# A change to a kernel

A Trainium2 kernel in Tile. Each change is traced through the code before it is run; then its result is given, and at the end why.

## The inputs

From the reference program:

~~~python
D_MODEL = 1024
BATCH = 1
SEQ = 256
DEPTH = 2
MEM_TOKENS = 256
M_HEADS = 4
M_WIDTH = D_MODEL // 2
M_DV = M_WIDTH // M_HEADS
M_DQK = M_DV // 2
M_QK_WIDTH = M_HEADS * M_DQK
M_CONV = 4
M_CHUNK = 64
F_HEADS = 8
F_WIDTH = D_MODEL // 2
F_DH = F_WIDTH // F_HEADS
F_BLOCK = 128
R_HEADS = 8
R_WIDTH = D_MODEL // 2
R_DH = R_WIDTH // R_HEADS
R_LORA_W = 64
R_LORA_A = 64
R_LORA_V = 32
R_LORA_G = 128
R_GN_EPS = 64e-5
N_BRANCH = 3
X_HEADS = 4
X_DH = D_MODEL // X_HEADS
D_FF_DENSE = 128 * ((8 * D_MODEL // 3 + 127) // 128)
N_EXPERTS = 8
TOP_K = 2
D_FF_EXPERT = 7 * D_MODEL // 2
DEEPNORM_ALPHA = (2.0 * DEPTH) ** 0.25
DEEPNORM_BETA = (8.0 * DEPTH) ** -0.25
LN_EPS = 1e-5
HEAD_NORM_EPS = 1e-6
kernel_name = 'hybrid_mlstm_fox_rwkv7_moe_deepnorm'
~~~

The reference program's inputs, by name, type and shape:

~~~text
x: float32 [1, 256, 1024]
mem: float32 [1, 256, 1024]
mem_ln_g: float32 [1024]
mem_ln_b: float32 [1024]
w_in_0: float32 [1024, 7952]
b_in_0: float32 [7952]
m_conv_0: float32 [4, 512]
m_norm_0: float32 [512]
m_up_0: float32 [512, 1024]
f_up_0: float32 [512, 1024]
r_mu_0: float32 [1792]
r_wbias_0: float32 [512]
r_wB_0: float32 [64, 512]
r_abias_0: float32 [512]
r_aB_0: float32 [64, 512]
r_gB_0: float32 [128, 512]
r_kk_0: float32 [512]
r_ka_0: float32 [512]
r_rk_0: float32 [512]
r_ln_g_0: float32 [512]
r_ln_b_0: float32 [512]
r_up_0: float32 [512, 1024]
w_out_0: float32 [1024, 1024]
ln1_g_0: float32 [1024]
ln1_b_0: float32 [1024]
x_wq_0: float32 [1024, 1024]
x_wkv_0: float32 [1024, 2048]
x_wo_0: float32 [1024, 1024]
ln2_g_0: float32 [1024]
ln2_b_0: float32 [1024]
ff_wgu_0: float32 [1024, 5632]
ff_wd_0: float32 [2816, 1024]
ln3_g_0: float32 [1024]
ln3_b_0: float32 [1024]
w_in_1: float32 [1024, 7984]
b_in_1: float32 [7984]
m_conv_1: float32 [4, 512]
m_norm_1: float32 [512]
m_up_1: float32 [512, 1024]
f_up_1: float32 [512, 1024]
r_mu_1: float32 [1824]
r_wbias_1: float32 [512]
r_wB_1: float32 [64, 512]
r_abias_1: float32 [512]
r_aB_1: float32 [64, 512]
r_vbias_1: float32 [512]
r_vB_1: float32 [32, 512]
r_gB_1: float32 [128, 512]
r_kk_1: float32 [512]
r_ka_1: float32 [512]
r_rk_1: float32 [512]
r_ln_g_1: float32 [512]
r_ln_b_1: float32 [512]
r_up_1: float32 [512, 1024]
w_out_1: float32 [1024, 1024]
ln1_g_1: float32 [1024]
ln1_b_1: float32 [1024]
x_wq_1: float32 [1024, 1024]
x_wkv_1: float32 [1024, 2048]
x_wo_1: float32 [1024, 1024]
ln2_g_1: float32 [1024]
ln2_b_1: float32 [1024]
ex_router_1: float32 [1024, 8]
ex_router_b_1: float32 [8]
ex_wgu_1: float32 [8, 1024, 7168]
ex_wd_1: float32 [8, 3584, 1024]
ln3_g_1: float32 [1024]
ln3_b_1: float32 [1024]
~~~

## The kernel

This version passes the check below. Parts that the changes do not touch are left out, as marked.

~~~python
import math
from contextlib import ExitStack
import numpy as np
import concourse.bass as bass
import concourse.tile as tile
from concourse import mybir
F32 = mybir.dt.float32
F32R = mybir.dt.float32r
BF = mybir.dt.bfloat16
U8 = mybir.dt.uint8
U32 = mybir.dt.uint32
AF = mybir.ActivationFunctionType
OP = mybir.AluOpType
AX = mybir.AxisListType
PSUM = bass.MemoryType.PSUM
P = 128
D = 1024
S = 256
KD = D // P
RW = 512
DFF = 2816
KF = DFF // P
NE = 8
DFE = 3584
KE = DFE // P
GE = DFE // 512
ALPHA = (2.0 * 2) ** 0.25
LN_EPS = 1e-5
HN_EPS = 1e-6
GN_EPS = 64e-5
DECAY = math.exp(-0.5)
NEG = -30000.0
def in_layout(l):
    cols = [('m_qk', 512), ('m_v', 512), ('m_o', 512), ('m_i', 4), ('m_f', 4), ('f_q', 512), ('f_k', 512),
            ('f_v', 512), ('f_f', 8), ('gate', 3072), ('r_r', 512), ('r_k', 512), ('r_v', 512), ('r_w', 64),
            ('r_a', 64), ('r_g', 128)]
    if l:
        cols.append(('r_vres', 32))
    out, s = {}, 0
    for n, w in cols:
        out[n] = (s, s + w)
        s += w
    return out
def small_tile(get, like):
    z = [np.zeros(like + (n,), np.float32) for n in (32, 28, 28, 24)]
    v = get('r_vres') if get('r_vres') is not None else z[0]
    return np.concatenate([v, get('m_i'), z[1], get('m_f'), z[2], get('f_f'), z[3]], axis=-1)
# ... lines 48 to 54 stand in the diff
    for o in ORDER:
        if o[0] == 'p':
            out += [f'r_{t}{o[1]}' for t in 'rkv']
        elif o == 'm':
            out += [f'm_qk{j}' for j in range(4)]
        elif o == 'f':
            out += [f'f_{t}{j}' for t in 'qk' for j in range(4)]
    return out
FM_TILES = fm_order()
MIXED = ['A', 'B', 'C'] + [f'r_{t}{j}' for j in range(4) for t in 'rkv']
def fm_tile(name, get, like):
    if name == 'A':
        return np.concatenate([get('r_w'), get('r_a')], axis=-1)
    if name == 'B':
        return get('r_g')
    if name == 'C':
        return small_tile(get, like)
    j = int(name[-1])
    return get(name[:-1])[..., j * P:(j + 1) * P]
def chunked(w, n):
    k, c = w.shape
    return np.ascontiguousarray(w.reshape(k // P, P, c // n, n).transpose(2, 1, 0, 3)).reshape(c // n, P, -1)
def row_chunked(w, r):
    k, c = w.shape
    return np.ascontiguousarray(w.reshape(k // (r * P), r, P, c).transpose(0, 2, 1, 3)).reshape(k // (r * P), P, -1)
VEC_SPEC = {}
# ... lines 81 to 96 left out
def pack(inputs):
# ... lines 98 to 106 left out
    for l in range(2):
# ... lines 108 to 112 left out
        def gb(n):
# ... lines 114 to 123 left out
        A[f'b_tm_{l}'] = np.concatenate([gb('m_v'), gb('m_o'), gb('f_v')]).reshape(1, -1)
        for t in FM_TILES:
            put(f'b.{t}.{l}', fm_tile(t, gb, ()))
        put(f'b.gate.{l}', gb('gate'))
# ... lines 128 to 151 left out
    A['router'] = np.ascontiguousarray(I['ex_router_1'].reshape(KD, P, NE).transpose(1, 0, 2))
    A['router_b'] = I['ex_router_b_1'].reshape(1, NE)
    A['ex_wgu'] = np.ascontiguousarray(
        I['ex_wgu_1'].reshape(NE, 4, 2, P, 2 * GE, 512).transpose(0, 4, 1, 3, 2, 5)).reshape(NE, 2 * GE, 4, P, 1024)
# ... lines 156 to 160 left out
def constants():
    r, c = np.arange(P)[:, None], np.arange(P)[None, :]
    parts = [('ident', r == c), ('strict', c > r)]
    for v in range(4, 7):
        parts.append((f'lvl{v}', ((r >> (v + 1)) == (c >> (v + 1))) & ((r >> v) % 2 == 1) & ((c >> v) % 2 == 0)))
    parts.append(('m16', (r // 16) == (c // 16)))
    parts.append(('ndel', -1.0 * ((r % 16) == np.arange(16)[None, :])))
    parts.append(('blk', (r // 64) == (c // 64)))
    parts.append(('hsel', (r // 64) == np.arange(2)[None, :]))
    parts.append(('selc', -1.0 * (r == 32 + np.arange(4)[None, :])))
    parts.append(('self', -8.0 * (r == 96 + np.arange(8)[None, :])))
    parts += [('incl', c >= r), ('negst', NEG * (c < r)), ('negts', NEG * (c > r))]
    n, out = 0, []
    for name, a in parts:
        CST[name] = (n, a.shape[1])
        n += a.shape[1]
        out.append(a.astype(np.float32))
    return np.concatenate(out, axis=1)
class Model:
    def __init__(self, ctx, tc, A, out, dbg=None):
        self.ctx, self.tc, self.nc, self.A, self.out, self.dbg = ctx, tc, tc.nc, A, out, dbg or {}
# ... lines 182 to 186 left out
    def setup(self, ip):
        nc, tc, ctx, A = self.nc, self.tc, self.ctx, self.A
        self.cp = ctx.enter_context(tc.tile_pool(name="const", bufs=1))
        self.xp = ctx.enter_context(tc.tile_pool(name="resid", bufs=1))
        self.stat = ctx.enter_context(tc.tile_pool(name="stat", bufs=4))
        constants()
        ncst, nall = CST['incl'][0], CST['negts'][0] + P
        self.ident = self.cp.tile([P, P], F32, name="ident")
# ... lines 195 to 197 left out
        nc.scalar.dma_start(self.ident, A['cst'][:, :P])
# ... lines 199 to 214 left out
        nc.vector.tensor_copy(self.identb, self.ident)
# ... lines 216 to 228 left out
        self.zeros = zero.to_broadcast([P, S])
# ... lines 230 to 235 left out
    def chunk(self, src, kt, n):
        nc, e = self.nc, kt * n
        pool, nraw = self._turn(0)
        raw = pool.tile([P, 1024], F32, name="raw", tag="raw", bufs=nraw)
        pool, nparts = self._turn(1)
        hi = pool.tile([P, 1024], F32R, name="whi", tag="whi", bufs=nparts)
        lo = pool.tile([P, 1024], F32R, name="wlo", tag="wlo", bufs=nparts)
        nc.sync.dma_start(raw[:, :e], src)
        nc.scalar.copy(hi[:, :e], raw[:, :e])
        eng = nc.gpsimd if self.aside and self.aside.pop(0) else nc.vector
        eng.tensor_tensor(lo[:, :e], raw[:, :e], hi[:, :e].bitcast(F32), op=OP.subtract)
        f = lambda t: t[:, :e].rearrange("p (k n) -> p k n", k=kt)
        return f(hi), f(lo)
    def stream(self, ctx, raw, parts, side="left"):
        pool = ctx.enter_context(self.tc.tile_pool(name=f"stream_{side}", bufs=1, side=side, reuse_waits="tile"))
        self.ring(ctx, [pool, raw], [pool, parts])
    def ring(self, ctx, *slots):
        self.rings.append(slots)
        self.used.update({id(r): [self.count] * r[1] for r in slots})
        ctx.callback(lambda: self.rings.remove(slots))
# ... lines 256 to 260 left out
    def psum(self, ctx, side="left", **banks):
        for n in 'grapyto':
            setattr(self, n + 'p', ctx.enter_context(self.tc.tile_pool(
                name="ps_" + n, bufs=banks[n], space=PSUM, side=side, reuse_waits="tile")) if n in banks else None)
    def mm3(self, ps, wh, wl, xh, xl, kt, w_stat, wsl, xsl, first=True, last=True):
        nc = self.nc
        n = 0
        for k in range(kt):
            for a, b in ((wh, xh), (wh, xl), (wl, xh)):
                w, x = a[:, k, wsl], b[:, k, xsl]
                l, r = (w, x) if w_stat else (x, w)
                nc.tensor.matmul(ps, l, r, start=first and n == 0, stop=last and n == 3 * kt - 1)
                n += 1
    def split(self, hi, lo, src):
        self.nc.scalar.copy(hi, src)
        self.nc.vector.tensor_tensor(lo, src, hi.bitcast(F32), op=OP.subtract)
    def to_fm(self, pp, xt, xh, xl, tt, h):
        nc = self.nc
        ps = pp.tile([P, 4, P], F32, name="tp", tag="t")
        for k in range(4):
            nc.tensor.transpose(ps[:, k], xt[:, (4 * h + k) * P:(4 * h + k + 1) * P], self.ident)
        o = (slice(None), slice(4 * h, 4 * h + 4), slice(tt * P, (tt + 1) * P))
        self.split(xh[o], xl[o], ps)
    def load_ln(self, name):
        t = self.rs.tile([P, 2, D], F32, name="lngb")
        self.nc.scalar.dma_start(t, self.A[name].to_broadcast([P, 2, D]))
# ... lines 287 to 300 left out
    def layer_norm(self, r, out, gb, half=None, then=None):
        nc = self.nc
        mean, rstd = self.moments(r, half)
        for h in range(2):
            s = slice(h * 512, (h + 1) * 512)
            nc.vector.scalar_tensor_tensor(out[:, s], r[:, s], mean, gb[0][:, s], op0=OP.subtract, op1=OP.mult)
            nc.vector.scalar_tensor_tensor(out[:, s], out[:, s], rstd, gb[1][:, s], op0=OP.mult, op1=OP.add)
            if then:
                then(h)
    def residual(self, tt, ps, gb, xh, xl):
        nc, xt = self.nc, self.xt
        r = self.rs.tile([P, D], F32, name="lnr", bufs=2)
        def add(h):
            s = slice(h * 512, (h + 1) * 512)
            nc.vector.scalar_tensor_tensor(r[:, s], xt[:, tt, s], ALPHA, ps[h], op0=OP.mult, op1=OP.add)
        self.layer_norm(r, xt[:, tt], gb, add, lambda h: self.to_fm(self.tp, xt[:, tt], xh, xl, tt, h))
    def out_proj(self, W, xs, tail, lname, xh, xl, done=None):
        gb = self.load_ln(lname)
        n = W.shape[0]
        ps = [[self.op.tile([P, 512], F32, name="ops", tag="o") for h in range(2)] for tt in range(2)]
        def part(k, w, tt, h):
            self.mm3(ps[tt][h], *w, *xs(k), 1, False, slice(h * 512, (h + 1) * 512), slice(tt * P, (tt + 1) * P),
                     first=k == 0, last=k == n - 1)
        for k in range(n - tail):
            w = self.chunk(W[k], 1, D)
            for tt in range(2):
                for h in range(2):
                    part(k, w, tt, h)
        ws = [self.chunk(W[k], 1, D) for k in range(n - tail, n)]
        self.aside = [False] * (7 - tail) + [True] * ASIDE
        for tt in range(2):
            for h in range(2):
                for i, w in enumerate(ws):
                    part(n - tail + i, w, tt, h)
            self.residual(tt, ps[tt], gb, xh, xl)
            if done:
                done(tt)
    def attention(self, l, xh, xl, v_first, lc):
        tc, nc, A = self.tc, self.nc, self.A
        with ExitStack() as ctx:
            hp = ctx.enter_context(tc.tile_pool(name="mx_h", bufs=1, reuse_waits="tile"))
            self.acc = hp.tile([P, KD, S], F32, name="acc")
            with ExitStack() as c2:
                self.psum(c2, g=2, r=2, a=2, p=1, y=1)
                self.tp = self.ap
                self.wk = wk = c2.enter_context(tc.tile_pool(name="mx_w", bufs=1, reuse_waits="tile"))
                self._mixer_heads(l, xh, xl, v_first)
            self.dump(f'merged{l}', self.acc)
            self.rs = lc.enter_context(tc.tile_pool(name="xres", bufs=1, side="right", reuse_waits="tile"))
            self.stream(lc, 4, 4, side="right")
            with ExitStack() as c2:
                self.psum(c2, g=2, t=2, o=4)
                wk = c2.enter_context(tc.tile_pool(name="x_w", bufs=1, reuse_waits="tile"))
                self.xt = self.rs.tile([P, 2, D], F32, name="xt")
                for tt in range(2):
                    nc.scalar.dma_start(self.xt[:, tt], (self.xd if l else A['x'])[:, tt])
                mh = wk.tile([P, KD, S], F32R, name="mgh", tag="oh")
                ml = wk.tile([P, KD, S], F32R, name="mgl", tag="ol")
                for q in range(4):
                    o = (slice(None), slice(2 * q, 2 * q + 2))
                    nc.scalar.activation(mh[o], self.acc[o], AF.Copy, scale=0.5)
                    nc.vector.scalar_tensor_tensor(ml[o], self.acc[o], 0.5, mh[o].bitcast(F32), op0=OP.mult,
                                                   op1=OP.subtract)
                memp = (ctx if l else lc).enter_context(tc.tile_pool(name="mem", bufs=1, side="right", reuse_waits="tile"))
                self.mem = [memp.tile([P, KD, S], F32R, name=f"mem{i}") for i in range(2)]
                vt = wk.tile([P, 2, D], F32, name="vt")
                kT = wk.tile([P, KD, S], F32, name="kT")
                nc.scalar.dma_start(kT, self.memT)
                for q in range(4):
                    o = (slice(None), slice(2 * q, 2 * q + 2))
                    self.split(*[m[o] for m in self.mem], kT[o])
# ... lines 372 to 385 left out
    def _mixer_heads(self, l, xh, xl, v_first):
        nc, wk, gp = self.nc, self.wk, self.gp
        A = self.A
        full = slice(0, S)
        def fm(*names):
            for i, t in enumerate(names):
                if i % 2 == 0:
                    ps = gp.tile([P, 2, S], F32, name="fps", tag="g")
                w = self.chunk(A[f'w_fm_{l}'][FM_TILES.index(t)], KD, P)
                self.mm3(ps[:, i % 2], *w, xh, xl, KD, True, slice(0, P), full)
                yield i, t, ps[:, i % 2]
        def tm(n):
            ps = [gp.tile([P, RW], F32, name="fps", tag="g") for _ in range(2)]
            for q in range(4):
                w = self.chunk(A[f'w_tm_{l}'][n, q], 2, RW)
                k = slice(2 * q, 2 * q + 2)
                for tt in range(2):
                    self.mm3(ps[tt], *w, xh[:, k], xl[:, k], 2, False, slice(0, RW), slice(tt * P, (tt + 1) * P),
                             first=q == 0, last=q == 3)
# ... lines 405 to 409 left out
        def bias_tm(i):
            t = wk.tile([P, RW], F32, name="b_tm", bufs=1)
            nc.scalar.dma_start(t, A[f'b_tm_{l}'][:, i * RW:(i + 1) * RW].to_broadcast([P, RW]))
            return t
        self.grams = []
        for i in range(8):
            g = wk.tile([P, 512], F32, name=f"gram{i}")
            nc.gpsimd.memset(g, 0.0)
            self.grams.append(g)
        mm = wk.tile([P, 3, S], F32, name="mm")
        for i, t, ps in fm(*'ABC'):
# ... lines 421 to 488 left out
        for o in ORDER:
# ... lines 490 to 508 left out
            else:
                if j == 2:
                    rh, rl = self._heads_out()
                    for i in range(4):
                        self.split(rh[:, i], rl[:, i], yf[i])
# ... lines 514 to 519 left out
                merged.append(j)
    def _gate_rows(self, l, pc):
        nc, wk = self.nc, self.wk
        lo = slice(64, 128)
        t = wk.tile([P, 3, S], F32, name="lsg", tag="rx", bufs=4)
        nc.vector.scalar_tensor_tensor(t[lo, 0], pc[lo], -1.0, pc[lo], op0=OP.mult, op1=OP.max)
        nc.scalar.activation(t[lo, 1], t[lo, 0], AF.Exp, scale=-1.0)
        nc.scalar.activation(t[lo, 2], t[lo, 1], AF.Ln, bias=1.0)
        nc.vector.scalar_tensor_tensor(t[lo, 0], pc[lo], 0.0, t[lo, 2], op0=OP.min, op1=OP.subtract)
# ... lines 529 to 531 left out
        nc.vector.tensor_tensor_scan(q[lo], t[lo, 0], self.zeros[lo], 0.0, op0=OP.add, op1=OP.add)
        nc.scalar.copy(t[lo, 1], t[lo, 0])
        nc.scalar.copy(t[64:68, 1], pc[32:36])
        nc.vector.tensor_tensor(q[0:4], t[64:68, 1], q[64:68], op=OP.subtract)
        nc.vector.tensor_tensor_scan(q[32:36], q[0:4], self.zeros[0:4], 0.0, op0=OP.max, op1=OP.max)
        ps = self.tp.tile([P, 2, P], F32, name="tp", tag="a")
        for tt in range(2):
            nc.tensor.transpose(ps[:, tt], q[:, tt * P:(tt + 1) * P], self.ident)
        self.qc = wk.tile([P, 2, P], F32, name="gcol")
        nc.scalar.copy(self.qc, ps)
# ... lines 542 to 546 left out
    def _bcast(self, name, h):
        return self.c(name)[:, h:h + 1].to_broadcast([P, P])
    def _mlstm(self, l, qk, v1, mo, mh, ml):
        nc, wk = self.nc, self.wk
        num = wk.tile([P, 2, 4, P + 1], F32, name="mnum", tag="w4", bufs=4)
        for h in range(4):
            j, r = h // 2, slice((h % 2) * 64, (h % 2) * 64 + 64)
# ... lines 554 to 567 left out
            nm = self.ap.tile([P, 2, P + 1], F32, name="mnm", tag="a")
            nc.tensor.matmul(nm[:, 0], w[:, 0:128], v1[:, 0, h], start=True, stop=True)
            nc.tensor.matmul(nm[:, 1], w[:, 128:256], v1[:, 0, h], start=True, stop=False)
            nc.tensor.matmul(nm[:, 1], w[:, 256:384], v1[:, 1, h], start=False, stop=True)
            nc.scalar.copy(num[:, :, h], nm)
# ... lines 573 to 592 left out
        for tt in range(2):
            m4 = mo[:, tt].rearrange("p (h d) -> p h d", h=4)
            nc.vector.scalar_tensor_tensor(m4, m4, 1.0, num[:, tt, :, 0:P], op0=OP.add, op1=OP.mult)
        for k in range(4):
            ps = self.tp.tile([P, 2, P], F32, name="tp", tag="a")
            for tt in range(2):
                nc.tensor.transpose(ps[:, tt], mo[:, tt, k * P:(k + 1) * P], self.ident)
# ... lines 600 to 603 left out
    def _fox(self, l, fq, fk, fv, fh, fl):
        nc, wk = self.nc, self.wk
        for j in range(4):
            pts = []
            for hh in range(2):
                h = 2 * j + hh
                r = slice(hh * 64, hh * 64 + 64)
# ... lines 611 to 631 left out
                pt = self.ap.tile([P, 384], F32, name="fpt", tag="a")
                for i in range(3):
                    nc.tensor.transpose(pt[:, i * P:(i + 1) * P], p[:, i * P:(i + 1) * P], self.ident)
                ptb = wk.tile([P, 384], F32, name="fptb", bufs=2)
                nc.scalar.copy(ptb, pt)
                pts.append(ptb)
            ot = self.ap.tile([P, S], F32, name="fot", tag="a")
            for hh in range(2):
                r, d = slice(hh * 64, hh * 64 + 64), slice(j * P + hh * 64, j * P + hh * 64 + 64)
                nc.tensor.matmul(ot[r, :], fv[:, 0, d], pts[hh][:, 0:256], start=True, stop=False)
                nc.tensor.matmul(ot[r, 128:256], fv[:, 1, d], pts[hh][:, 256:384], start=False, stop=True)
            self.split(fh[:, j], fl[:, j], ot)
    def _rwkv_pre(self, l, j, x, v_first):
        nc, wk, pp = self.nc, self.wk, self.pp
        vec, ident = self.v, self.ident
        cols = slice(j * P, (j + 1) * P)
# ... lines 648 to 677 left out
        for tt in range(2):
# ... lines 679 to 682 left out
        nc.vector.tensor_copy(sq.rearrange("p (a b) -> p a b", b=64),
                              ss[:, 4:8].rearrange("p (a b) -> p a b", b=1).to_broadcast([P, 4, 64]))
        for tt in range(2):
            s = slice(tt * P, (tt + 1) * P)
            nc.tensor.transpose(sp[:, 256 + tt * P:256 + (tt + 1) * P], sq[:, s], ident)
        kk = kr
        nc.vector.tensor_tensor(kk, kr, sp[:, 256:512], op=OP.mult)
# ... lines 690 to 694 left out
        nc.vector.tensor_tensor(a, kk, a, op=OP.mult)
        bon = wk.tile([P, S], F32, name="bon", tag="bon", bufs=4)
        nc.vector.scalar_tensor_tensor(bon, r, vec(f'r_rk.{l}', j), k, op0=OP.mult, op1=OP.mult)
        bp = pp.tile([P, S], F32, name="rbp", tag="p")
        nc.tensor.matmul(bp, self.c('blk'), bon, start=True, stop=True)
        nc.vector.tensor_tensor(bon, bp, v, op=OP.mult)
# ... lines 701 to 704 left out
        for c in range(2):
            s = slice(c * P, (c + 1) * P)
# ... lines 707 to 716 left out
        nc.vector.tensor_tensor(KR[:, :, 0], h3(kk), L[:, :, 0:P], op=OP.mult)
# ... lines 718 to 721 left out
        for c in range(2):
            nc.tensor.transpose(vp[:, c], v[:, c * P:(c + 1) * P], ident)
            nc.tensor.transpose(vp[:, 2 + c], BX[:, 0, c], ident)
        vt = wk.tile([P, 4, P], F32, name="vt", tag="vt", bufs=4)
        nc.scalar.copy(vt, vp)
        return KR, BX, vt, bon, lm
    def _rwkv_chain(self, l, pairs, yfull):
        nc, wk, rp = self.nc, self.wk, self.rp
        vec, ident = self.v, self.ident
        n = 4 * len(pairs)
        M = []
        for j, (KR, BX, vt, bon, lm) in pairs:
            for hh in range(2):
                q = slice(hh * 64, hh * 64 + 64)
                for c in range(2):
# ... lines 737 to 743 left out
                    M.append(m.rearrange("p (a b) -> p a b", a=4))
# ... lines 745 to 755 left out
        nc.gpsimd.tensor_scalar(z, self.c('ndel')[:, None, :].to_broadcast([P, n, 16]), -1.0, None, op0=OP.mult)
        for t in range(15):
# ... lines 758 to 761 left out
            nc.gpsimd.tensor_tensor(zt[:, :, :w], z[:, :, t:t + 1].to_broadcast([P, n, w]), bb[:, :, t + 1:], op=OP.mult)
            nc.gpsimd.tensor_tensor(z[:, :, t + 1:], z[:, :, t + 1:], zt[:, :, :w], op=OP.subtract)
        for i in range(n):
            nc.gpsimd.tensor_tensor(ZX[:, i, 0].rearrange("p (b c) -> p b c", b=8),
                                    z[:, i, None, :].to_broadcast([P, 8, 16]),
                                    m16.rearrange("p (b c) -> p b c", b=8), op=OP.mult)
        for g in range(0, n, 4):
            zp = rp.tile([P, 4, P], F32, name="rzz", tag="r")
            for i in range(4):
                nc.tensor.transpose(zp[:, i], ZX[:, g + i, 0], ident)
            nc.scalar.copy(ZX[:, g:g + 4, 1], zp)
        for lv in range(4, 7):
            for g in range(0, n, 4):
# ... lines 775 to 777 left out
                nc.vector.tensor_tensor(WT[:, g:g + 4], wp, self.c(f'lvl{lv}')[:, None, :].to_broadcast([P, 4, P]),
# ... lines 779 to 796 left out
        heads = [slice(0, 64), slice(64, 128)]
        for c in range(2):
            ups = []
            for p, (j, (KR, BX, vt, bon, lm)) in enumerate(pairs):
                up = rp.tile([P, 2, P], F32, name="ru", tag="r")
                ups.append(up)
                if c:
                    nc.tensor.matmul(up[:, 0], KR[:, 1, 0], stt[:, p], start=True, stop=False)
                for hh, o in enumerate(heads):
                    nc.tensor.matmul(up[:, 0, o], M[4 * p + 2 * hh + c][:, 2], vt[:, c, o], start=c == 0,
                                     stop=c == 0 or hh == 1)
                nc.scalar.copy(rr[:, p, c], up[:, 0])
            for p in range(np_):
                for hh, o in enumerate(heads):
                    nc.tensor.matmul(ups[p][:, 1, o], ZX[:, 4 * p + 2 * hh + c, 0], rr[:, p, c, o], start=True, stop=True)
                nc.scalar.activation(un[:, p, c], ups[p][:, 1], AF.Copy, scale=-1.0)
            for p, (j, (KR, BX, vt, bon, lm)) in enumerate(pairs):
                if c == 0:
# ... lines 815 to 817 left out
                    nc.vector.scalar_tensor_tensor(stt[:, p], s1, lm[:, 3:4], self.c('blk'), op0=OP.mult, op1=OP.mult)
                if c:
                    nc.tensor.matmul(yp[:, p, 1], KR[:, 1, 1], stt[:, p], start=True, stop=False)
                for hh, o in enumerate(heads):
# ... lines 822 to 824 left out
        for p, (j, (KR, BX, vt, bon, lm)) in enumerate(pairs):
            cols = slice(j * P, (j + 1) * P)
# ... lines 827 to 835 left out
            for i in range(4):
                o = slice((i % 2) * 64, (i % 2) * 64 + 64)
# ... lines 838 to 840 left out
            for c in range(2):
                nc.tensor.transpose(yt[:, 0, c * P:(c + 1) * P], yn[:, c], ident)
# ... lines 843 to 846 left out
    def _gates(self, l, xh, xl, b):
        nc, gp = self.nc, self.gp
        out = []
        for c in range(4):
            gps = gp.tile([P, 2, S], F32, name="fps", tag="g")
            if c % 2 == 0:
                th = self.wk.tile([P, 4, S], F32, name="gth", tag="w4", bufs=4)
            for i in range(2):
                w = self.chunk(self.A[f'w_gate_{l}'][8 * b + 2 * c + i], KD, P)
                self.mm3(gps[:, i], *w, xh, xl, KD, True, slice(0, P), slice(0, S))
                out.append(th[:, c % 2 * 2 + i])
# ... lines 858 to 860 left out
    def _merge(self, l, first, uname, gates, hh, hl):
        nc, gp = self.nc, self.gp
        for c in range(4):
            ups = gp.tile([P, 2, S], F32, name="ups", tag="g")
            u = self.chunk(self.A[f'{uname}_{l}'][c], 4, 256)
            for i in range(2):
                self.mm3(ups[:, i], *u, hh, hl, 4, True, slice(i * P, (i + 1) * P), slice(0, S))
            for i in range(2):
                n = 2 * c + i
                th, acc = gates[n], self.acc[:, n]
                if first:
                    nc.vector.scalar_tensor_tensor(acc, th, 1.0, ups[:, i], op0=OP.add, op1=OP.mult)
                else:
                    nc.vector.scalar_tensor_tensor(th, th, 1.0, ups[:, i], op0=OP.add, op1=OP.mult)
                    nc.gpsimd.tensor_tensor(acc, acc, th, op=OP.add)
    def memory(self):
        nc, A, wk = self.nc, self.A, self.wk
        r = wk.tile([P, 2, D], F32, name="mem", tag="ZX", bufs=1)
        for tt in range(2):
# ... lines 880 to 882 left out
        for h in range(2):
            mt = wk.tile([P, 4, S], F32, name="memT", tag="WT", bufs=1)
            for q in range(2):
                ps = self.tp.tile([P, 2, S], F32, name="mtp", tag="a")
                for i in range(2):
                    k = 4 * h + 2 * q + i
                    for tt in range(2):
                        nc.tensor.transpose(ps[:, i, tt * P:(tt + 1) * P], r[:, tt, k * P:(k + 1) * P], self.ident)
# ... lines 891 to 893 left out
    def keys(self, l, c, kT):
        ps = self.gp.tile([P, 2, S], F32, name="xps", tag="g")
        for i in range(2):
            w = self.chunk(self.A[f'x_wk_{l}'][2 * c + i], KD, P)
            self.mm3(ps[:, i], *w, *self.mem, KD, True, slice(0, P), slice(0, S))
            self.nc.scalar.copy(kT[:, i], ps[:, i])
# ... lines 900 to 904 left out
    def values(self, l, n, vt):
        ps = [self.gp.tile([P, 512], F32, name="xps", tag="g") for _ in range(2)]
        mh, ml = self.mem
        for q in range(4):
            w = self.chunk(self.A[f'x_wv_{l}'][n, q], 2, 512)
            k = slice(2 * q, 2 * q + 2)
            for tt in range(2):
                self.mm3(ps[tt], *w, mh[:, k], ml[:, k], 2, False, slice(0, 512), slice(tt * P, (tt + 1) * P),
                         first=q == 0, last=q == 3)
        for tt in range(2):
            self.nc.scalar.copy(vt[:, tt, n * 512:(n + 1) * 512], ps[tt])
    def cross(self, l, wk, xh, xl, vt, kT):
        nc, A, gp, op = self.nc, self.A, self.gp, self.op
        full = slice(0, S)
# ... lines 919 to 925 left out
        oh = wk.tile([P, KD, S], F32R, name="oh", tag="oh")
        ol = wk.tile([P, KD, S], F32R, name="ol", tag="ol")
        def attend(h, p):
            pt = self.tp.tile([P, 2, S], F32, name="xpt", tag="t")
            for mt in range(2):
                for tt in range(2):
                    nc.tensor.transpose(pt[:, mt, tt * P:(tt + 1) * P], p[:, tt, mt * P:(mt + 1) * P], self.ident)
            ptb = wk.tile([P, 2, S], F32, name="xptb", bufs=2)
            nc.scalar.copy(ptb, pt)
            po = gp.tile([P, 2, S], F32, name="xo", tag="g")
            for i in range(2):
                o = slice(h * 256 + i * P, h * 256 + (i + 1) * P)
                for mt in range(2):
                    nc.tensor.matmul(po[:, i], vt[:, mt, o], ptb[:, mt], start=mt == 0, stop=mt == 1)
            self.split(oh[:, 2 * h:2 * h + 2], ol[:, 2 * h:2 * h + 2], po)
        ps_ = []
        for h in range(4):
            ps = gp.tile([P, 2, S], F32, name="xps", tag="g")
            qT = wk.tile([P, 2, S], F32, name="qT", bufs=2)
            for i in range(2):
                w = self.chunk(A[f'x_wq_{l}'][2 * h + i], KD, P)
                self.mm3(ps[:, i], *w, xh, xl, KD, True, slice(0, P), full)
                nc.scalar.copy(qT[:, i], ps[:, i])
# ... lines 949 to 964 left out
            ps_.append(p)
# ... lines 966 to 976 left out
    def dense(self, l, xh, xl):
        tc, nc, A = self.tc, self.nc, self.A
        full = slice(0, S)
        with ExitStack() as ctx:
            self.psum(ctx, g=3, t=1, o=4)
            gp = self.gp
            wk = ctx.enter_context(tc.tile_pool(name="d_w", bufs=1, reuse_waits="tile"))
            hh = wk.tile([P, KF, S], F32R, name="hh")
            hl = wk.tile([P, KF, S], F32R, name="hl")
            for c in range(KF // 2):
                gps = gp.tile([P, 2, S], F32, name="dps", tag="g")
                ups = gp.tile([P, 2, S], F32, name="dps", tag="g")
                for ps, o in ((gps, 0), (ups, KF)):
                    for i in range(2):
                        w = self.chunk(A['ff_wgu_0'][o + 2 * c + i], KD, P)
                        self.mm3(ps[:, i], *w, xh, xl, KD, True, slice(0, P), full)
                t = wk.tile([P, 2, S], F32, name="dsl", bufs=2)
                nc.scalar.activation(t, gps, AF.Silu)
                nc.vector.tensor_tensor(t, t, ups, op=OP.mult)
                self.split(hh[:, 2 * c:2 * c + 2], hl[:, 2 * c:2 * c + 2], t)
            self.out_proj(A['ff_wd_0'], lambda k: (hh[:, k:k + 1], hl[:, k:k + 1]), 6, f'ln3_{l}', xh, xl,
                          lambda tt: nc.sync.dma_start(self.xd[:, tt], self.xt[:, tt]))
            self.keys_ahead(wk, (2, 3))
            self.dump(f'x3_{l}', self.xt)
    def moe(self, l, xh, xl):
        tc, nc, A = self.tc, self.nc, self.A
        xt = self.xt
        with ExitStack() as ctx:
# ... lines 1005 to 1011 stand in the diff
            rwp = wk.tile([P, KD, 2, NE], F32R, name="rwp")
            rb = wk.tile([P, NE], F32, name="rb")
            nc.scalar.dma_start(rw, A['router'])
# ... lines 1015 to 1024 stand in the diff
            nc.gpsimd.tensor_scalar(tie, it[:, :NE], 0.0625, None, op0=OP.mult)
            nc.gpsimd.memset(tie[:, 0:1], FIRST)
            self.caps = caps = wk.tile([P, 2, NE], F32, name="ecaps")
            for i, half in enumerate((slice(0, NE // 2), slice(NE // 2, NE))):
                nc.gpsimd.memset(caps[:, 0, half], (128.0, 64.0)[i])
                nc.gpsimd.memset(caps[:, 1].rearrange("p (b a) -> p a b", a=2)[:, i], (128.0, 64.0)[i])
            nc.gpsimd.memset(caps[:, 0, 0:1], FIRST + 128.0)
            lg = wk.tile([P, 2, NE], F32, name="elg")
            mx = wk.tile([P, 2, NE], F32, name="emx")
            ix = wk.tile([P, 2, NE], U32, name="eix")
            ixf = wk.tile([P, 2, NE], F32, name="eixf")
            oh = wk.tile([P, 2, 2, NE], F32, name="eoh")
            sel = wk.tile([P, 2, NE], F32, name="esel")
            pos = wk.tile([P, 2, NE], F32, name="epos")
            pp = tp.tile([P, 5, NE], F32, name="epp", tag="t")
            for tt in range(2):
                lp = self.gp.tile([P, 2, NE], F32, name="elp", tag="g")
                for k in range(KD):
                    for part in (xh, xl):
                        nc.tensor.matmul(lp.rearrange("p a b -> p (a b)"), part[:, k, tt * P:(tt + 1) * P],
                                         rwp[:, k].rearrange("p a b -> p (a b)"), start=k == 0 and part is xh,
                                         stop=k == KD - 1 and part is xl)
                nc.vector.tensor_tensor(lg[:, tt], lp[:, 0], rb, op=OP.add)
                nc.vector.tensor_tensor(lg[:, tt], lg[:, tt], lp[:, 1], op=OP.add)
                nc.vector.max(mx[:, tt], lg[:, tt])
                nc.vector.max_index(ix[:, tt], mx[:, tt], lg[:, tt])
                nc.vector.tensor_copy(ixf[:, tt], ix[:, tt])
                for k in range(2):
                    nc.vector.tensor_scalar(oh[:, tt, k], it[:, :NE], ixf[:, tt, k:k + 1], None, op0=OP.is_equal)
                nc.vector.tensor_tensor(sel[:, tt], oh[:, tt, 0], oh[:, tt, 1], op=OP.add)
            for tt in range(2):
# ... lines 1056 to 1058 left out
                nc.vector.scalar_tensor_tensor(pos[:, tt], pp[:, tt], 1.0, sel[:, tt], op0=OP.add, op1=OP.mult)
                nc.vector.tensor_scalar(pos[:, tt], pos[:, tt], -1.0, None, op0=OP.add)
# ... lines 1061 to 1064 left out
            for h in range(2):
                for tt in range(2):
                    o = (slice(None), tt, slice(h * 512, (h + 1) * 512))
                    nc.scalar.copy(th[o], xt[o])
                    nc.gpsimd.tensor_tensor(tl[o], xt[o], th[o].bitcast(F32), op=OP.subtract)
            def order():
# ... lines 1071 to 1079 left out
                nc.vector.tensor_tensor(M, turn.rearrange("p (e o) -> p e o", o=1).to_broadcast([P, NE, NE]),
                                        it[:, None, :NE].to_broadcast([P, NE, NE]), op=OP.is_equal)
                def in_turn(out, src):
                    pr = wk.tile([P, 2, NE, NE], F32, name="epr", bufs=2)
                    nc.vector.tensor_tensor(pr, src[:, :, None, :].to_broadcast([P, 2, NE, NE]),
                                            M[:, None].to_broadcast([P, 2, NE, NE]), op=OP.mult)
                    nc.vector.tensor_reduce(out, pr, axis=AX.X, op=OP.add)
                self.pos = wk.tile([P, 2, NE], F32, name="epos2")
                in_turn(self.pos, pos)
# ... lines 1089 to 1099 left out
                self.comb = wk.tile([P, 2, NE], F32, name="ecomb2")
                in_turn(self.comb, comb)
                over = wk.tile([P, NE + 1], F32, name="eover")
                nc.vector.tensor_tensor(over[:, :NE], srt, caps[:, 0], op=OP.subtract)
                nc.vector.tensor_reduce(over[:, NE:], over[:, :NE], axis=AX.X, op=OP.max)
                self.most = wk.tile([1, 1], U32, name="ecni")
                nc.vector.tensor_scalar(self.most, over[0:1, NE:], 0.0, None, op0=OP.max)
            def final(gb):
                for tt in range(2):
                    y = self.rs.tile([P, D], F32, name="y", tag="lnr", bufs=2)
                    self.layer_norm(xt[:, tt], y, gb, None, lambda h: nc.sync.dma_start(
                        self.out[:, tt, h * 512:(h + 1) * 512], y[:, h * 512:(h + 1) * 512]))
            self.pos = pos
            final(self.experts(0, th, tl, order))
            most = nc.values_load(self.most[0:1, 0:1], min_val=0, max_val=S)
            with tc.If(most > 0):
                final(self.experts(1, th, tl))
    def raw_chunk(self, src):
        pool, nraw = self._turn(0)
        raw = pool.tile([P, 1024], F32, name="raw", tag="raw", bufs=nraw)
        self.nc.sync.dma_start(raw, src)
        return raw
    def experts(self, blk, th, tl, then=None):
        nc, wk, A, xt = self.nc, self.ewk, self.A, self.xt
        tp, gp = self.tp, self.gp
        if blk:
# ... lines 1126 to 1168 stand in the diff
                e = nc.values_load(self.ids[0:1, rank:rank + 1], engines=[mybir.EngineType.SP], min_val=0, max_val=NE - 1)
                flat = lambda a: a.rearrange("o p n -> (o p) n")
                wgu = lambda n, q: flat(A['ex_wgu'][bass.ds(e, 1), n, q])
                wd = lambda n: flat(A['ex_wd'][bass.ds(e, 1), n])
# ... lines 1173 to 1239 stand in the diff
            cg = self.stat.tile([P, NE], F32, name="ecg")
            nc.vector.tensor_copy(cg, cp)
            yh = self.rs.tile([P, D], F32R, name="eyh", tag="lnr", bufs=2)
            yl = self.rs.tile([P, D], F32R, name="eyl", tag="lnr", bufs=2)
            for h in range(2):
                s = slice(h * 512, (h + 1) * 512)
                nc.scalar.activation(yh[:, s], acc[h], AF.Copy, scale=cg[:, j:j + 1])
                nc.vector.scalar_tensor_tensor(yl[:, s], acc[h], cg[:, j:j + 1], yh[:, s].bitcast(F32), op0=OP.mult,
                                               op1=OP.subtract)
            for tt in range(2):
                for h in range(2):
                    s = slice(h * 512, (h + 1) * 512)
                    ps = tp.tile([P, 512], F32, name="esc", tag="t")
                    for i, q in enumerate((yh, yl)):
# ... lines 1254 to 1260 stand in the diff
        ip = ic.enter_context(tc.tile_pool(name="x0", bufs=1, side="right", reuse_waits="tile"))
        xt = ip.tile([P, 2, D], F32, name="xt0")
        for tt in range(2):
            nc.sync.dma_start(xt[:, tt], A['x'][:, tt])
        self.setup(ip)
        xp = self.xp
        dp = self.ctx.enter_context(tc.tile_pool(name="dram", bufs=1, space=bass.MemoryType.DRAM))
        self.xd = dp.tile([P, 2, D], F32, name="xd")
        vf = dp.tile([P, 4, S], F32, name="vfirst")
        self.memT = dp.tile([P, KD, S], F32, name="memT")
        self.kT1 = dp.tile([P, KD, S], F32, name="kT1")
        xh = xp.tile([P, KD, S], F32R, name="xh", tag="xf", bufs=2)
        xl = xp.tile([P, KD, S], F32R, name="xl", tag="xf", bufs=2)
        with ic:
            self.psum(ic, side="right", t=2)
            for tt in range(2):
                for h in range(2):
                    self.to_fm(self.tp, xt[:, tt], xh, xl, tt, h)
        self.rings, self.aside, self.used, self.count = [], [], {}, 0
        self.stream(self.ctx, 3, 3)
        stop = self.dbg.get('stop', 99)
        for l in range(2):
            with ExitStack() as lc:
                self.attention(l, xh, xl, vf, lc)
                if stop <= 3 * l + 2:
# ... lines 1286 to 1289 left out
def body(tc, A, out, dbg=None):
    with ExitStack() as ctx:
        Model(ctx, tc, A, out, dbg).run()
# ... lines 1293 to 1304 left out
~~~

## The check

Each version is built for the chip and then run in the instruction-level simulator with its race detector on. The run must end, and the outputs must be finite and agree with the reference within bounds. A version can fail by a data race, a semaphore race, a deadlock, NaN or inf, wrong values, a read of memory that it has not written, or a refusal by the build. The simulator fills memory that was never written with NaN and refuses most reads of bytes that still belong to an earlier tile. Tile gives a tile its slot at its first write; tiles of one tag take their slots in the order in which the code first writes them, while other ready work may be reordered; a deadlock over slots is found when the kernel is built. The race detector takes semaphore waits and drains, with what follows from them, as order. Queue order serves between TensorE's matmuls and transposes, except in the row-tile case below; on another engine it does not order a compute instruction's write after an earlier compute instruction's read, whatever the distance. It also counts as data races, when nothing orders them, two engines on one PSUM bank and 32-partition quadrant, reads included; two matmuls from different row tiles of one tiling mode into one bank and quadrant; and two Pool instructions in which different Q7 cores both read or both write the same 16 partitions, the cores being counted from each operand's start partition. A wait on an engine's compute instruction covers its earlier compute instructions. Most reads of SBUF or PSUM bytes last written under another tensor's name are refused, padding included.

## Change 1, to the kernel above

~~~diff
--- before.py
+++ after.py
@@ -48,7 +48,8 @@
 AHEAD = 2000
 ASIDE = 3
 FIRST = 65536.0
-RAWS = 8
+RAWS = 6
+XGS = 5
 ORDER = 'm p0 q0 p1 q1 c0 f p2 q2 p3 q3 x g0 g1 c1 h2 g2'.split()
 def fm_order():
     out = ['A', 'B', 'C']
@@ -1005,7 +1006,7 @@
             pool = lambda n: ctx.enter_context(tc.tile_pool(name=n, bufs=1, reuse_waits="tile"))
             self.bp, self.rawp, wk = pool("e_b"), pool("e_raw"), pool("e_w")
             self.ewk = wk
-            self.psum(ctx, g=2, a=2, t=2)
+            self.psum(ctx, g=2, a=4, t=2)
             tp = self.tp
             self.ring(ctx, [self.rawp, RAWS])
             rw = wk.tile([P, KD, NE], F32, name="rw")
@@ -1015,10 +1016,10 @@
             nc.scalar.dma_start(rb, A['router_b'].to_broadcast([P, NE]))
             self.split(rwp[:, :, 0], rwp[:, :, 1], rw)
             it2 = self.slots = wk.tile([P, 2, P], F32, name="eit")
-            nc.gpsimd.iota(it2[:, 1], pattern=[[1, P]], base=0, channel_multiplier=0, allow_small_or_imprecise_dtypes=True)
-            it = it2[:, 1]
+            nc.gpsimd.iota(it2[:, 0], pattern=[[1, P]], base=0, channel_multiplier=0, allow_small_or_imprecise_dtypes=True)
+            it = it2[:, 0]
             for i in range(2):
-                nc.gpsimd.tensor_copy(it2[:, 0, i * 64:(i + 1) * 64], it[:, 0:64])
+                nc.gpsimd.tensor_copy(it2[:, 1, i * 64:(i + 1) * 64], it[:, 0:64])
             ones = wk.tile([P, P], F32, name="eones")
             nc.gpsimd.memset(ones, 1.0)
             tie = wk.tile([P, NE], F32, name="etie")
@@ -1126,43 +1127,41 @@
             nc.vector.tensor_tensor(self.pos, self.pos, self.caps[:, 1:2].to_broadcast([P, 2, NE]), op=OP.subtract)
         small = lambda j: not blk and j % 2
         xg = {}
-        def gather(j, n):
-            b = self.bp.tile([P, 4, S], F32R, name="epb", tag="b", bufs=2)
+        def gather(j, lo=0, hi=2, b=None):
+            b = b or self.bp.tile([P, 4, S], F32R, name="epb", tag="b", bufs=2)
             pb, pbt = b[:, 0:2].rearrange("p t (i n) -> p t i n", i=2), b[:, 2:4]
-            for tt in range(2):
-                slots = self.slots[:, 1:2].to_broadcast([P, n, P]) if blk else self.slots[:, 1 - j % 2:][:, :n]
-                nc.vector.tensor_tensor(pb[:, tt, :n], slots,
-                                        self.pos[:, tt, j:j + n].rearrange("p (e o) -> p e o", o=1).to_broadcast([P, n, P]),
+            n, e = hi - lo, slice(j + lo, j + hi)
+            for tt in range(2):
+                slots = self.slots[:, 0:1].to_broadcast([P, n, P]) if blk else self.slots[:, lo:hi]
+                nc.vector.tensor_tensor(pb[:, tt, lo:hi], slots,
+                                        self.pos[:, tt, e].rearrange("p (e o) -> p e o", o=1).to_broadcast([P, n, P]),
                                         op=OP.is_equal)
             pf = pb.bitcast(F32)
-            x = []
-            for i in range(n):
-                t = [wk.tile([P, KD, P], F32R, name=nm, tag="xg", bufs=4) for nm in (("xgs",) if small(j + i) else
-                                                                                 ("xgh", "xgl"))]
-                x.append([t[0][:, :, 0:64], t[0][:, :, 64:P], t[0]] if small(j + i) else t)
+            x = {}
+            for i in range(lo, hi):
+                t = [wk.tile([P, KD, P], F32R, name=nm, tag="xg", bufs=XGS) for nm in (("xgs",) if small(j + i) else
+                                                                                   ("xgh", "xgl"))]
+                x[i] = [t[0][:, :, 0:64], t[0][:, :, 64:P], t[0]] if small(j + i) else t
             for k in range(0, KD, 2):
                 for part, src in enumerate((th, tl)):
                     ps = tp.tile([P, 2, 2 * P], F32, name="eg", tag="t")
                     for kk in range(2):
                         o = slice((k + kk) * P, (k + kk + 1) * P)
                         for tt in range(2):
-                            nc.tensor.matmul(ps[:, kk, :n * P], src[:, tt, o], pb[:, tt, :n].rearrange("p a b -> p (a b)"),
-                                             start=tt == 0, stop=tt == 1)
-                    for i in range(n):
+                            nc.tensor.matmul(ps[:, kk, :n * P], src[:, tt, o],
+                                             pb[:, tt, lo:hi].rearrange("p a b -> p (a b)"), start=tt == 0, stop=tt == 1)
+                    for i in range(lo, hi):
                         w = 64 if small(j + i) else P
-                        (nc.vector.tensor_copy if i or n == 1 and part else nc.scalar.copy)(
-                            x[i][part][:, k:k + 2], ps[:, :, i * P:i * P + w])
+                        nc.scalar.copy(x[i][part][:, k:k + 2], ps[:, :, (i - lo) * P:(i - lo) * P + w])
             ps = tp.tile([P, 2, S], F32, name="ept", tag="t")
-            for i in range(n):
+            for i in range(lo, hi):
                 for tt in range(2):
                     nc.tensor.transpose(ps[:, i, tt * P:(tt + 1) * P], pf[:, tt, i], self.ident)
-            nc.scalar.copy(pbt[:, :n], ps[:, :n])
-            for i in range(n):
+            nc.scalar.copy(pbt[:, lo:hi], ps[:, lo:hi])
+            for i in range(lo, hi):
                 xg[j + i] = (x[i], pf[:, :, i], pbt[:, i])
-        gather(0, 1)
-        if then:
-            then()
-        for j in range(NE):
+            return b
+        def expert(j):
             x, pf, pbt = xg.pop(j)
             rank = j // 2 + NE // 2 * (j % 2)
             if j or blk:
@@ -1173,67 +1172,74 @@
             else:
                 wgu = lambda n, q: A['ex_wgu'][0, n, q]
                 wd = lambda n: A['ex_wd'][0, n]
-            sl = self.rs.tile([P, 4, 512], F32, name="esl", tag="lngb")
-            if small(j):
-                nc.gpsimd.memset(sl[64:P], 0.0)
             acc = [self.ap.tile([P, 512], F32, name="eacc", tag="a") for _ in range(2)]
+            def block(i, c):
+                ps = gp.tile([P, 512], F32, name="egu", tag="g")
+                for q in range(4):
+                    wh, wl = self.chunk(wgu(i * GE + c, q), 2, 512)
+                    if not small(j):
+                        k = slice(2 * q, 2 * q + 2)
+                        self.mm3(ps, wh, wl, x[0][:, k], x[1][:, k], 2, False, slice(0, 512), slice(0, P),
+                                 first=q == 0, last=q == 3)
+                        continue
+                    for kk in range(2):
+                        for n, part in enumerate((wh, wl)):
+                            nc.tensor.matmul(ps, x[2][:, 2 * q + kk], part[:, kk], start=q + kk + n == 0,
+                                             stop=q == 3 and kk == 1 and n == 1)
+                if not small(j):
+                    return ps
+                f = wk.tile([64, 512], F32, name="efold")
+                nc.scalar.copy(f, ps[64:P])
+                nc.vector.tensor_tensor(f, f, ps[0:64], op=OP.add)
+                return f
             def down(c, ht):
                 for i in range(4):
                     src = wd(4 * c + i)
-                    if small(j):
+                    f, l = c == 0 and i == 0, c == GE - 1 and i == 3
+                    if small(j) and i < 2:
                         w = self.raw_chunk(src)
                         for h in range(2):
-                            nc.tensor.matmul(acc[h], ht[:, i], w[:, h * 512:(h + 1) * 512], start=c == 0 and i == 0,
-                                             stop=c == GE - 1 and i == 3)
+                            nc.tensor.matmul(acc[h], ht[0][:, i], w[:, h * 512:(h + 1) * 512], start=f, stop=l)
                         continue
                     w = self.chunk(src, 1, D)
                     for h in range(2):
-                        self.mm3(acc[h], *w, ht[:, 0, i:i + 1], ht[:, 1, i:i + 1], 1, False, slice(h * 512, (h + 1) * 512),
-                                 slice(0, P), first=c == 0 and i == 0, last=c == GE - 1 and i == 3)
+                        s = slice(h * 512, (h + 1) * 512)
+                        if small(j):
+                            for n, part in enumerate(w):
+                                nc.tensor.matmul(acc[h], ht[1][:, i - 2].rearrange("p a b -> p (a b)"), part[:, 0, s],
+                                                 start=f and n == 0, stop=l and n == 1)
+                        else:
+                            self.mm3(acc[h], *w, ht[:, 0, i:i + 1], ht[:, 1, i:i + 1], 1, False, s, slice(0, P),
+                                     first=f, last=l)
             ht = None
             for c in range(GE):
-                ps = gp.tile([P, 2, 512], F32, name="egu", tag="g")
-                for i in range(2):
-                    for q in range(4):
-                        w = self.chunk(wgu(i * GE + c, q), 2, 512)
-                        k = slice(2 * q, 2 * q + 2)
-                        if small(j):
-                            for kk in range(2):
-                                for n, part in enumerate(w):
-                                    nc.tensor.matmul(ps[:, i], x[2][:, 2 * q + kk], part[:, kk], start=q + kk + n == 0,
-                                                     stop=q == 3 and kk == 1 and n == 1)
-                        else:
-                            self.mm3(ps[:, i], *w, x[0][:, k], x[1][:, k], 2, False, slice(0, 512), slice(0, P),
-                                     first=q == 0, last=q == 3)
+                t = sl[:, j % 2, c % 2]
                 if small(j):
-                    t = sl[0:64, c % 4]
-                    f = wk.tile([64, 2, 512], F32, name="efold")
-                    nc.scalar.copy(f, ps[64:P])
-                    nc.vector.tensor_tensor(f, f, ps[0:64], op=OP.add)
-                    nc.scalar.activation(t, f[:, 0], AF.Silu)
-                    nc.vector.tensor_tensor(t, t, f[:, 1], op=OP.mult)
-                else:
-                    t = sl[:, c % 4]
-                    nc.scalar.activation(t, ps[:, 0], AF.Silu)
-                    nc.vector.tensor_tensor(t, t, ps[:, 1], op=OP.mult)
+                    t = t[0:64]
+                g = block(0, c)
+                nc.scalar.activation(t, g, AF.Silu)
+                u = block(1, c)
+                nc.vector.tensor_tensor(t, t, u, op=OP.mult)
                 if ht is not None:
                     down(c - 1, ht)
-                pt = self.tp.tile([P, 4, P], F32, name="eht", tag="t")
+                pt = tp.tile([P, 4, P], F32, name="eht", tag="t")
                 for i in range(4):
-                    nc.tensor.transpose(pt[:, i], sl[:, c % 4, i * P:(i + 1) * P], self.ident)
+                    nc.tensor.transpose(pt[:, i], sl[:, j % 2, c % 2, i * P:(i + 1) * P], self.ident)
                 if small(j):
-                    ht = wk.tile([P, 4, P], F32, name="ehf", tag="eh", bufs=2)
-                    nc.scalar.copy(ht, pt)
+                    ht = [wk.tile([P, 2, P], F32, name="ehf", tag="ehf", bufs=2),
+                          wk.tile([P, 2, 2, 64], F32R, name="ehs", tag="ehs", bufs=2)]
+                    nc.scalar.copy(ht[0], pt[:, 0:2])
+                    self.split(ht[1][:, :, 0], ht[1][:, :, 1], pt[:, 2:4, 0:64])
                 else:
                     ht = wk.tile([P, 2, 4, P], F32R, name="ehl", tag="eh", bufs=2)
                     self.split(ht[:, 0], ht[:, 1], pt)
-            if j % 2 == 0:
-                gather(j + 1, min(2, NE - 1 - j))
+                yield
             down(GE - 1, ht)
             if j == NE - 1:
                 gb = [self.rawp.tile([P, D], F32, name="lngb", tag="raw", bufs=RAWS) for _ in range(2)]
                 for i in range(2):
                     nc.scalar.dma_start(gb[i], A['ln3_1'][:, i].to_broadcast([P, D]))
+                out.extend(gb)
             cp = tp.tile([P, NE], F32, name="ecp", tag="t")
             for tt in range(2):
                 nc.tensor.matmul(cp, pf[:, tt], self.comb[:, tt], start=tt == 0, stop=tt == 1)
@@ -1254,7 +1260,26 @@
                         nc.tensor.matmul(ps, pbt[:, tt * P:(tt + 1) * P], q[:, s], start=i == 0, stop=i == 1)
                     nc.vector.scalar_tensor_tensor(xt[:, tt, s], xt[:, tt, s], 1.0 if j or blk else ALPHA, ps,
                                                    op0=OP.mult, op1=OP.add)
-        return gb
+        out = []
+        sl = self.rs.tile([P, 2, 2, 512], F32, name="esl", tag="lngb")
+        if not blk:
+            for i in range(2):
+                nc.gpsimd.memset(sl[64:P, 1, i], 0.0)
+        b = gather(0, 0, 1)
+        if then:
+            then()
+        gather(0, 1, 2, b)
+        for j in range(0, NE, 2):
+            a, b = expert(j), expert(j + 1)
+            next(a)
+            for c in range(GE - 1):
+                next(a)
+                next(b)
+            if j + 2 < NE:
+                gather(j + 2)
+            for p in (a, b, b):
+                next(p, None)
+        return out
     def run(self):
         nc, tc, A = self.nc, self.tc, self.A
         ic = ExitStack()
~~~

### Trace

1. Hunks in order.
 - Constants: `RAWS` goes from 8 to 6, and `XGS = 5` is new (tag "xg", formerly 4 slots).
 - `moe` PSUM: the "a" pool goes from 2 to 4.
 - Slot table: the iota moves from `it2[:, 1]` to `it2[:, 0]`, and the doubled 0..63 row moves to `it2[:, 1]`.
 - `gather(j, lo, hi, b)`: works on a pair, may fill half of `epb`, and does all evacuations on ScalarE.
 - `expert(j)`: becomes a generator. `egu` shrinks to one bank, `efold` to [64,512]. `down` for small experts splits i<2 (F32) from i>=2 (F32R). New tags are "ehf" and "ehs".
 - `sl` is made once as [P,2,2,512]; the driver loop interleaves two experts and returns `out`.

2. PSUM. Formerly `egu` was [P,2,512] F32, which is 2 banks, so 2*2+2+2 = 8. Now `egu` is [P,512], 1 bank, and `elp` of the same tag is smaller. The sum is 2+4+2 = 8 banks. The tag "t" tiles (`eg`, `ept`, `eht`) are each 2 KiB. It fits.

3. SBUF per partition. "xg" gains 4 KiB, raw loses 8 KiB, "ehf" is 2x1 KiB, "ehs" is 2x1 KiB, and `efold` goes from 4 to 2 KiB. The net is -2 KiB. `sl` stays 8 KiB under "lngb". No growth.

4. Slot table. For `blk` 0, `self.slots[:, lo:hi]` with (0,1) gives the iota for the even expert; (1,2) gives 0..63 twice for the odd one; (0,2) gives both. The old code with odd j took row 0 (doubled) and then row 1, so the pairing agrees. For `blk` 1, `self.slots[:, 0:1]` is the iota. `it` is still the iota, so the `it[:, :NE]` readers are unchanged. The Pool copies read `it2[:, 0]` and write `it2[:, 1]`, all from partition 0, so the same core serves the same partitions.

5. Half-filled `epb`. `gather(0, 0, 1)` writes `pb[:, tt, 0:1]`, multiplies with `pb[:, tt, 0:1]`, transposes `pf[:, tt, 0]` and writes `pbt[:, 0:1]`. After `then()`, `gather(0, 1, 2, b)` writes the other halves with `self.pos` already reordered. The evacuation reads `(i - lo) * P`, which is column 0 for i=1 and n=1, the columns that the matmul wrote. No unwritten byte is read.

6. Generator order. `next(a)` runs c=0. The six trips run a with c=1..6 and b with c=0..5. Then come `gather(j+2)`, a's tail, b's c=6 and b's tail. Each generator yields 7 times (GE = 3584/512 = 7), so the final three `next(p, None)` calls exhaust both. `xg.pop(j+1)` runs at b's first `next`, after the pair was gathered. `out.extend(gb)` runs in expert 7's tail before `return out`.

7. Does "xg" with 5 slots deadlock in `blk` 0? First writes run h0, l0, s1 (slots 0,1,2), then in gather(2) h2, s3, l2: slots 3, 4, and one more. Expert 0's seven blocks are all written before gather(2), so h0 and l0 can be free. l2 takes one of their slots. gather(4) needs h4, s5, l4: l0, s1 and h2 are finished. For gather(6), s3, l2 and h4 are also finished. Closed.

8. The same in `blk` 1, where every expert takes two tiles: h0, l0, h1, l1 use slots 0 to 3. gather(2) writes h2 (slot 4), h3 and l2 (the slots of h0 and l0), l3. The live set is h1, l1, h2, h3, l2, so l3 must wait for h1 or l1, whose last reads are expert 1's c=6, written after the gather. Does that release depend on l3? Expert 1's `block(0, 6)` and `block(1, 6)` need raw, whi, wlo and "g" slots. The gather uses none of these. The chunks written between are a's `down(6)`, which need a's `ht` (written before the gather) and a's `acc`. "g" needs only the Silu and multiply of b's c=5.

9. The remaining dependency there is tag "t": a's `ecp` and `esc` queue behind the blocked `eg`. But b's c=6 matmuls do not need them; only `eht` does, afterwards. So those matmuls are ready work that can be scheduled past the blocked copy, and h1 is then freed. No cycle appears in the printed lines; `_turn` is left out.

10. "eh" with 2 buffers in `blk` 1, shared by a and b: after each trip one `ht` of a and one of b are live. `down(c - 1, ht)` comes before the new `ht` write, so the writer's own old slot is free. "a" with 4: two `acc` per expert, and the next pair's first write at c=1 follows both tails. `epb` with 2: this pair plus the next. All hold.

11. `sl` contents. In `blk` 0 odd experts write `t[0:64]`, while the transpose reads 128 partitions of `sl[:, 1, c % 2]`. The memset covers `sl[64:P, 1, i]` for i=0,1, and no one else writes those rows. In `blk` 1 the full 128 rows are written. The two Pool memsets are disjoint in the free dimension.

12. Small `down`. For i<2, `ht[0][:, i]` has zero columns for rows 64..127, so `acc[64:]` gets 0. For i>=2 the stationary is hi in columns 0..63 and lo in 64..127, so `acc[64:]` holds the lo contribution. Is it lost? `pbt` for an odd expert comes from the doubled slots, so rows n and n+64 both map to the same token, and `cg` gives both rows the same weight. The scatter adds them: the value is complete. Flags: start at c=0, i=0; stop at c=6, i=3, n=1. In one bank each `acc[h]` holds a single group, so no `first_mm` clears another's bits, the hazard on the Trainium skill's PSUM page.

13. `efold`, one buffer: Silu reads the first `f` before `block(1, c)` writes the second, so the slot turns over. The ScalarE copy precedes the VectorE add through `f`, so the two do not meet on the bank. In `split(..., pt[:, 2:4, 0:64])` VectorE reads hi, which orders it after ScalarE. VectorE has one PSUM input in each, as the Trainium skill's PSUM page requires.

14. `gb` takes 2 of 6 raw slots in expert 7's tail, after its last `chunk`, with the matching `bufs=RAWS`.

15. Weighing: the riskiest new access is the first write of l3 in `blk` 1. It is closed by `block`'s matmuls needing only tag "g" and the chunk slots, not the gather. The small expert's lo rows are closed by the doubled slots. The forecast is a pass, the residue being the omitted `_turn` and the scheduler in step 9.

Verdict before the run: it passes the check (chance of passing: 80 in 100).

### Result

The version passed the check. It also gave the right result on a Trainium2 chip.

## Why change 1 passed

A near version was refused by the build:

~~~text
ValueError: Not enough space for pool "e_w" with 40.5625 kb per partition, max_allocated=0 in MemoryType.SB. There was 37.34375 kb per partition left
  Pool allocated at kernel.py:1007
  line 1326, in kernel: body(tc, A, out)
  line 1315, in body: with ExitStack() as ctx:
~~~

From that version to this one (the hunks that bear on the fault; one other is left out):

~~~diff
--- before.py
+++ after.py
@@ -51,5 +51,4 @@
 RAWS = 6
 XGS = 5
-EPB = 3
 ORDER = 'm p0 q0 p1 q1 c0 f p2 q2 p3 q3 x g0 g1 c1 h2 g2'.split()
 def fm_order():
@@ -1129,18 +1128,19 @@
         small = lambda j: not blk and j % 2
         xg = {}
-        def gather(j, n=2):
-            b = self.bp.tile([P, 4, S], F32R, name="epb", tag="b", bufs=EPB)
+        def gather(j, lo=0, hi=2, b=None):
+            b = b or self.bp.tile([P, 4, S], F32R, name="epb", tag="b", bufs=2)
             pb, pbt = b[:, 0:2].rearrange("p t (i n) -> p t i n", i=2), b[:, 2:4]
-            for tt in range(2):
-                slots = self.slots[:, 0:1].to_broadcast([P, n, P]) if blk else self.slots[:, j % 2:][:, :n]
-                nc.vector.tensor_tensor(pb[:, tt, :n], slots,
-                                        self.pos[:, tt, j:j + n].rearrange("p (e o) -> p e o", o=1).to_broadcast([P, n, P]),
+            n, e = hi - lo, slice(j + lo, j + hi)
+            for tt in range(2):
+                slots = self.slots[:, 0:1].to_broadcast([P, n, P]) if blk else self.slots[:, lo:hi]
+                nc.vector.tensor_tensor(pb[:, tt, lo:hi], slots,
+                                        self.pos[:, tt, e].rearrange("p (e o) -> p e o", o=1).to_broadcast([P, n, P]),
                                         op=OP.is_equal)
             pf = pb.bitcast(F32)
-            x = []
-            for i in range(n):
+            x = {}
+            for i in range(lo, hi):
                 t = [wk.tile([P, KD, P], F32R, name=nm, tag="xg", bufs=XGS) for nm in (("xgs",) if small(j + i) else
                                                                                    ("xgh", "xgl"))]
-                x.append([t[0][:, :, 0:64], t[0][:, :, 64:P], t[0]] if small(j + i) else t)
+                x[i] = [t[0][:, :, 0:64], t[0][:, :, 64:P], t[0]] if small(j + i) else t
             for k in range(0, KD, 2):
                 for part, src in enumerate((th, tl)):
@@ -1188,5 +1189,5 @@
                 if not small(j):
                     return ps
-                f = wk.tile([64, 512], F32, name="efold", bufs=2)
+                f = wk.tile([64, 512], F32, name="efold")
                 nc.scalar.copy(f, ps[64:P])
                 nc.vector.tensor_tensor(f, f, ps[0:64], op=OP.add)
@@ -1265,8 +1266,8 @@
             for i in range(2):
                 nc.gpsimd.memset(sl[64:P, 1, i], 0.0)
-        gather(0, 1)
+        b = gather(0, 0, 1)
         if then:
             then()
-        gather(1, 1)
+        gather(0, 1, 2, b)
         for j in range(0, NE, 2):
             a, b = expert(j), expert(j + 1)
~~~

The place where the near version failed is SBUF. The near version asked 40.5625 KiB for `e_w` with 37.34375 KiB left, 3.21875 KiB too much. The message names `e_w`; that the lines below account for the gap is arithmetic from the printed shapes.

One `epb` tile, `[P, 4, S]` F32R, is 4 KiB per partition. `bufs=EPB` (3) against `bufs=2` gives back 4 KiB in `e_b`, which likely raises what is left to 41.34375 KiB. `efold`, `[64, 512]` F32, is 2 KiB; dropping its second buffer likely lowers `e_w` to 38.5625 KiB. That leaves 2.78125 KiB. The `epb` cut alone would cover the gap; the `efold` cut alone would not (neither alone was run).

Two `epb` slots suffice because `b = gather(0, 0, 1)` and `gather(0, 1, 2, b)` fill two halves of one tile. The near version's `gather(0, 1)` and `gather(1, 1)` took a tile each, and `gather(2)` needed a third while the tails of experts 0 and 1 still had to read `pf` and `pbt`. The deciding rule, that a pool must fit the space left, is the message's.

The trace in hindsight. The forecast was right. Step 3 decided the space: +4 -8 +2 +2 -2 = -2 KiB recounts correctly, and step 10's "`epb` with 2: this pair plus the next" supplies the other half. Step 3 formed no total against the limit; by the message the near version's 6 KiB more overshot by 3.21875 KiB.

Steps 8 and 9 put the main risk in the first write of l3 in `blk` 1. The order h2, h3, l2, l3 and the five live tiles recount correctly. Step 9 rested on the left-out `_turn` and on scheduler freedom; the accepted build settles that no slot cycle exists, and the correct result agrees with the doubled-slot sum of step 12.

To carry over. When a change interleaves two experts and keeps more tiles alive, add the bytes of every altered tag and buffer count across the pools sharing SBUF, and check that each reduced count still covers the tiles live at the overlap.
